# A change to a kernel

A Trainium2 kernel in Tile. Each change is traced through the code before it is run; then its result is given, and at the end why.

## The inputs

From the reference program:

~~~python
D_MODEL = 1024
BATCH = 1
SEQ = 128
DEPTH = 2
DEC_BATCH = 1
DEC_SEQ = 256
PAST_LEN = 128
GRID_W = 64
HEAD_DIM = 64
NA_HEADS = 4
NA_WIN_ROWS = 8
NA_WIN_COLS = 16
DIFF_HEADS = 4
DIFF_QK_DIM = 32
DIFF_V_DIM = 64
MLA_HEADS = 4
MLA_NOPE = 64
MLA_ROPE = 32
MLA_V = 64
MLA_KV_RANK = 128
SGU_GROUPS = 4
SGU_GROUP_DIM = 64
SGU_CHUNK = 128
D_FF = 4 * D_MODEL
ROPE_BASE = 10000.0
QBLOCK = 128
EPS = 1e-6
NEG_INF = -1e30
WIDTH_A = NA_HEADS * HEAD_DIM
WIDTH_B = DIFF_HEADS * DIFF_V_DIM
WIDTH_C = MLA_HEADS * MLA_V
WIDTH_D = SGU_GROUPS * SGU_GROUP_DIM
MIX_WIDTH = WIDTH_A + WIDTH_B + WIDTH_C + WIDTH_D
DIFF_QK_W = DIFF_HEADS * 2 * DIFF_QK_DIM
MLA_Q_W = MLA_HEADS * (MLA_NOPE + MLA_ROPE)
IN_SPLITS = (WIDTH_A, WIDTH_A, WIDTH_A, DIFF_QK_W, DIFF_QK_W, WIDTH_B,
             MLA_Q_W, MLA_KV_RANK, MLA_ROPE, WIDTH_D, WIDTH_D)
IN_COLS = 3 * WIDTH_A + 2 * DIFF_QK_W + WIDTH_B + MLA_Q_W + MLA_KV_RANK + MLA_ROPE + 2 * WIDTH_D
_first_inputs = setup_inputs
~~~

The reference program's inputs, by name, type and shape:

~~~text
x_prompt: float32 [1, 128, 1024]
x_sample: float32 [1, 256, 1024]
cache_na_k: float32 [1, 2, 4, 128, 64]
cache_na_v: float32 [1, 2, 4, 128, 64]
cache_diff_k: float32 [1, 2, 4, 128, 64]
cache_diff_v: float32 [1, 2, 4, 128, 64]
cache_mla_ckv: float32 [1, 2, 128, 128]
cache_mla_kpe: float32 [1, 2, 128, 32]
c: float32 [1, 1024]
c_ctx: float32 [1024]
w_ada: float32 [2, 1024, 6144]
b_ada: float32 [2, 6144]
g_mix: float32 [2, 1024]
g_ffn: float32 [2, 1024]
w_in: float32 [2, 1024, 2592]
w_out: float32 [2, 1024, 1024]
na_rpb: float32 [2, 4, 15, 31]
diff_lq1: float32 [2, 32]
diff_lk1: float32 [2, 32]
diff_lq2: float32 [2, 32]
diff_lk2: float32 [2, 32]
diff_g_subln: float32 [2, 64]
mla_g_ckv: float32 [2, 128]
mla_w_uk: float32 [2, 128, 256]
mla_w_uv: float32 [2, 128, 256]
sgu_g: float32 [2, 4, 64]
sgu_w: float32 [2, 4, 128, 128]
sgu_b: float32 [2, 4, 128]
w_ff1: float32 [2, 1024, 4096]
w_ff2: float32 [2, 4096, 1024]
g_final: float32 [1024]
~~~

## The kernel

This version passes the check below. Parts that the changes do not touch are left out, as marked.

~~~python
import math
from itertools import chain
from contextlib import ExitStack
import numpy as np
import concourse.bass as bass
import concourse.tile as tile
from concourse import mybir
from concourse.masks import make_identity
from concourse._compat import with_exitstack
F32 = mybir.dt.float32
F32R = mybir.dt.float32r
AF = mybir.ActivationFunctionType
ALU = mybir.AluOpType
AX = mybir.AxisListType
PSUM = bass.MemoryType.PSUM
P = 128
L = 2
D = 1024
KD = D // P
TP = 128
TS = 256
T = TP + TS
TX = T + 2
FF = 4096
KF = FF // P
EPS = 1e-6
LAG = 2
FILL_A = (2.9, 0.34)
FILL_B = (4.5, 0.34)
FILL_C = (2.5, 0.7)
GRID_W = 64
NBT = 13
NV1 = 512
NV2 = 416
SC_A = 64.0 ** -0.5
SC_B = 32.0 ** -0.5
SC_C = 96.0 ** -0.5
GELU_C = 2.0 * math.sqrt(2.0 / math.pi)
GELU_A = 0.044715
_SMALL = [
    ("lam", 128), ("sgu_b", 256), ("sgu_w", 512), ("na_v", 256), ("diff_v", 256),
    ("ckv", 128), ("kpe", 128), ("w_uk", 256), ("w_uv", 256),
]
SM = {}
_o = 0
for _n, _w in _SMALL:
    SM[_n] = (_o, _o + _w)
    _o += _w
SMW = _o
_VEC = [("m", 16)] + [
    (f"{n}{l}", w) for l in range(L)
    for n, w in (("b_ada", 48), ("g_mix", 8), ("g_ffn", 8), ("g_sub", 1), ("g_ckv", 1), ("sgu_g", 2))
] + [("g_final", 8)]
VC = {}
_o = 0
# ... lines 56 to 58 left out
VCW = _o
_GLOBAL = [
# ... lines 61 to 63 left out
GL = {}
# ... lines 65 to 68 left out
GLW = _o
@with_exitstack
def hybrid_step(ctx: ExitStack, tc: tile.TileContext, I, O):
    nc = tc.nc
    const = ctx.enter_context(tc.tile_pool(name="const", bufs=1))
    lay = ctx.enter_context(tc.tile_pool(name="lay", bufs=2))
    wp = ctx.enter_context(tc.tile_pool(name="wp", bufs=1))
    act = ctx.enter_context(tc.tile_pool(name="act", bufs=1))
    wk = ctx.enter_context(tc.tile_pool(name="wk", bufs=2))
    ps = ctx.enter_context(tc.tile_pool(name="ps", bufs=1, space=PSUM))
    uid = [0]
    def nm(s):
        uid[0] += 1
        return f"{s}_{uid[0]}"
    def sb(pool, shape, tag, bufs=None, dt=F32):
        return pool.tile(shape, dt, name=nm(tag), tag=tag, bufs=bufs)
    def pst(tag, bufs, shape=(P, 512)):
        return ps.tile(list(shape), F32, name=nm(tag), tag=tag, bufs=bufs)
    def ps_mm():
        return pst("mm", 2)
    def ps_ada():
        return pst("ada", 1)
    def ps_s():
        return pst("s", 2)
    def ps_t():
        return pst("t", 2)
    def ps_o():
        return pst("o", 1)
    PAIRS = 24
    def pair(shape=(P, 2, T), dt=F32):
        n = shape[1] * shape[2]
        t = act.tile([P, n], dt, name=nm("pair"), tag="pair", bufs=PAIRS, padded_shape=[P, 2 * TX])
        return t.rearrange("p (a b) -> p a b", a=shape[1])
    def hiloX():
        t = pair([P, 2, TX], F32R)
        return t[:, 0, :], t[:, 1, :]
    def hilo():
        t = pair(dt=F32R)
        return t[:, 0, :], t[:, 1, :]
    nc.scalar.preload_act_table_set("natural_log_exp_and_others")
    vec = const.tile([P, VCW], F32, name="vec")
    nc.sync.dma_start(vec, I["vec"])
    x = const.tile([P, KD, T], F32, name="x")
    nc.sync.dma_start(x[:, 0:2, :], I["x"][:, 0:2, :])
    gl = const.tile([P, GLW], F32, name="gl")
    def V(n):
        a, b = VC[n]
        return vec[:, a:b]
    def G(n):
        a, b = GL[n]
        return gl[:, a:b]
    ident = const.tile([P, P], F32, name="ident")
    make_identity(nc, ident)
    ones = const.tile([P, P], F32, name="ones")
    nc.vector.memset(ones, 1.0)
    ones64 = const.tile([P, P], F32, name="ones64")
# ... lines 125 to 127 left out
    eps_t = const.tile([P, 1], F32, name="eps_t")
    nc.vector.memset(eps_t, EPS)
    mT = V("m").rearrange("p (k v) -> p k v", v=2)
    sT = const.tile([P, KD, 32], F32, name="sT")
    nc.vector.memset(sT, 0.0)
    sig = const.tile([P, KD, 2], F32, name="sig")
    nc.vector.tensor_scalar_max(sig, mT, -80.0)
    nc.scalar.activation(sig, sig, AF.Exp, scale=-1.0)
# ... lines 136 to 140 left out
    def load_layer(l):
        t = sb(lay, [P, SMW], "small", 1)
        nc.sync.dma_start(t, I["small"][l])
        small_sb[l] = t
    def S(l, n):
        a, b = SM[n]
        return small_sb[l][:, a:b]
    def load_raw(src, n):
        raw = wp.tile([P, n], F32, name=nm("raw"), tag="raw", bufs=7, padded_shape=[P, 1024])
        nc.sync.dma_start(raw, src)
        return raw
    def load_split(src, n, pool=False):
        raw = load_raw(src, n)
        hi = wp.tile([P, n], F32R, name=nm("whi"), tag="whi", bufs=4, padded_shape=[P, 1024])
        lo = wp.tile([P, n], F32R, name=nm("wlo"), tag="wlo", bufs=4, padded_shape=[P, 1024])
        nc.scalar.copy(hi, raw)
        (nc.gpsimd if pool else nc.vector).tensor_sub(lo, raw, hi.bitcast(F32))
        return hi, lo
    def split(src, hi, lo):
        nc.scalar.copy(hi, src)
        nc.vector.tensor_sub(lo, src, hi.bitcast(F32))
    def mm3(out, l, r, start, stop):
        nc.tensor.matmul(out, lhsT=l[0], rhs=r[0], start=start, stop=False)
        nc.tensor.matmul(out, lhsT=l[0], rhs=r[1], start=False, stop=False)
        nc.tensor.matmul(out, lhsT=l[1], rhs=r[0], start=False, stop=stop)
    E = {}
    todo = []
    def fill(n=1):
        for _ in range(n):
            while todo:
                try:
                    next(todo[0])
                    break
                except StopIteration:
                    todo.pop(0)
    def ada_done(l, g):
        while (l, g) not in E:
            fill()
        return E[l, g]
    def ada(l, g):
        acc = ps_ada()
        for k in range(KD):
            raw = [load_raw(I["w_ada"][l, g, k, h], 1024) for h in range(2)]
            for j in range(4):
                nc.tensor.matmul(
                    acc[32 * j:32 * j + 32, :],
                    lhsT=sT[:, k, :],
                    rhs=raw[j // 2][:, (j % 2) * 512:(j % 2) * 512 + 512],
                    start=(k == 0), stop=(k == KD - 1),
                )
            yield
        e = sb(wk, [P, 512], "pc", 3)
        nc.scalar.copy(e, acc)
        tp = ps_t()
        for b in range(4):
            nc.tensor.transpose(tp[:, b * P:(b + 1) * P], e[:, b * P:(b + 1) * P], ident)
        eT = sb(lay, [P, 16, 2], f"eT{g}")
        bias = V(f"b_ada{l}")[:, 16 * g:16 * g + 16]
        nc.vector.tensor_tensor(
            eT.rearrange("p (j b) v -> p j b v", j=4),
            tp.rearrange("p (b j q) -> p j b q", b=4, j=4)[:, :, :, 0:2],
            bias.rearrange("p (j b o) -> p j b o", j=4, o=1).to_broadcast([P, 4, 4, 2]),
            ALU.add,
        )
        E[l, g] = eT
    def silu_rows():
        t = sb(act, [P, 2 * D], "kC", 1)
        nc.sync.dma_start(t, I["m_rows"])
        for c in range(0, 2 * D, 512):
            u = sb(wk, [P, 512], "pc", 3)
            nc.vector.tensor_scalar_max(u, t[:, c:c + 512], -40.0)
            nc.scalar.activation(u, u, AF.Exp, scale=-1.0)
            nc.scalar.activation(u, u, AF.Ln, bias=1.0)
            nc.scalar.activation(u, u, AF.Exp, scale=-1.0)
            nc.vector.tensor_mul(t[:, c:c + 512], t[:, c:c + 512], u)
        return t
# ... lines 217 to 230 left out
    def ada_quarter(q):
        acc = ps_ada()
        for c in range(4):
            raw = load_raw(I["w_ada0"][q, c], 1024)
            for i in range(2):
                k = 2 * c + i
                for j in range(4):
                    nc.tensor.matmul(
                        acc[32 * j:32 * j + 32, 0:P], lhsT=sT[:, k, :],
                        rhs=raw[:, i * 512 + j * P:i * 512 + (j + 1) * P],
                        start=(k == 0), stop=(k == KD - 1),
                    )
        e = sb(wk, [P, 512], "pc", 3)[:, 0:P]
        nc.scalar.copy(e, acc[:, 0:P])
        tp = ps_t()
        nc.tensor.transpose(tp[:, 0:P], e, ident)
        eT = sb(lay, [P, 2, 2, 2], "eTq", 4)
        bias = V("b_ada0")[:, 0:16].rearrange("p (s k o) -> p s k o", s=2, o=1)
        nc.vector.tensor_tensor(
            eT, tp[:, 0:P].rearrange("p (s k q) -> p s k q", s=2, k=2)[:, :, :, 0:2],
            bias[:, :, 2 * q:2 * q + 2, :].to_broadcast([P, 2, 2, 2]), ALU.add,
        )
        return eT
    def gain(scale, g):
        n = scale.shape[1]
        t = sb(lay, [P, KD, 2], "gain", 5)[:, 0:n, :]
        nc.vector.scalar_tensor_tensor(
            t, scale, 1.0, g.rearrange("p (k o) -> p k o", o=1).to_broadcast([P, n, 2]),
            ALU.add, ALU.mult,
        )
        return t
    def rsqrt(a, n, shape, tag, bufs=1):
        y = sb(wk, shape, tag, bufs)
        v = sb(wk, shape, tag + "v", 1)
        nc.scalar.activation(y, a, AF.Ln, scale=1.0 / n, bias=eps_t)
        nc.scalar.activation(y, y, AF.Exp, scale=-0.5)
        nc.vector.tensor_scalar(v, a, 1.0 / n, EPS, ALU.mult, ALU.add)
        nc.vector.tensor_mul(v, v, y)
        nc.vector.scalar_tensor_tensor(v, v, -0.5, y, ALU.mult, ALU.mult)
        nc.vector.scalar_tensor_tensor(y, v, 1.5, y, ALU.add, ALU.mult)
        return y
    def sq_add(acc, k):
        if k == 0:
            nc.scalar.activation(acc, x[:, 0, :], AF.Square)
            return
        s = sb(wk, [P, T], "h", 2)
        nc.scalar.activation(s, x[:, k, :], AF.Square)
        nc.vector.tensor_add(acc, acc, s)
    def x_rstd(acc):
        r = ps_t()
        nc.tensor.matmul(r[:, 0:T], lhsT=ones, rhs=acc, start=True, stop=True)
        return rsqrt(r[:, 0:T], float(D), [P, T], "xr", 2)
    def norm_h(k, rstd, gn, sh):
        h = sb(wk, [P, T], "h", 2)
        nc.gpsimd.tensor_mul(h, x[:, k, :], rstd)
        for v, (a, b) in enumerate(((0, TP), (TP, T))):
            nc.vector.tensor_scalar(
                h[:, a:b], h[:, a:b], gn[:, v:v + 1], sh[:, v:v + 1], ALU.mult, ALU.add
            )
        hi, lo = hilo()
        split(h, hi, lo)
        return hi, lo
    def gained(k, gn, sh):
        t = sb(wk, [P, TX], "rl", 2)
        for v, (a, b) in enumerate(((0, TP), (TP, T))):
            nc.vector.tensor_scalar_mul(t[:, a:b], x[:, k, a:b], gn[:, v:v + 1])
        nc.vector.tensor_copy(t[:, T:TX], sh)
        hi, lo = hiloX()
        split(t, hi, lo)
        return hi, lo
    def gelu(src, n):
        both = pair([P, 2, n])
        xs, t = both[:, 0, :], both[:, 1, :]
        nc.scalar.copy(xs, src)
        nc.scalar.activation(t, src, AF.Square)
        nc.vector.tensor_scalar(t, t, GELU_C * GELU_A, GELU_C, ALU.mult, ALU.add)
        nc.gpsimd.tensor_mul(t, t, xs)
        nc.vector.tensor_scalar_max(t, t, -40.0)
        nc.scalar.activation(t, t, AF.Exp, scale=-1.0)
        nc.scalar.activation(t, t, AF.Ln, bias=1.0)
        nc.scalar.activation(t, t, AF.Exp, scale=-1.0)
        return xs, t
    def rope(src, scale, out):
        raw = sb(wk, [P, TS], "rraw")
        nc.scalar.activation(raw, src, AF.Copy, scale=scale)
        rot = sb(wk, [P, TS], "rrot")
        nc.vector.stream_shuffle(rot, raw, [i ^ 8 for i in range(32)])
        nc.gpsimd.tensor_mul(raw, raw, G("cos"))
        nc.vector.tensor_mul(rot, rot, G("sin"))
        nc.vector.tensor_add(out, raw, rot)
    def proj_T(l, b, hs):
        w = load_split(I["w_inT"][l, b], 1024, b % 2)
        acc = ps_mm()
        for k in range(KD):
            mm3(acc[:, 0:T], [t[:, k * P:(k + 1) * P] for t in w], hs[k], k == 0, k == KD - 1)
            yield
        return acc
    def proj_V(l, part, hs):
        name, n, per = (("w_inV1", NV1, 2), ("w_inV2", NV2, 2))[part]
        acc = [ps_mm(), ps_mm(), ps_o()]
        for kk in range(KD // per):
            w = load_split(I[name][l, kk], per * n)
            for i in range(per):
                k = kk * per + i
                for t in range(3):
                    a = [q[:, t * P:(t + 1) * P] for q in hs[k]]
                    b = [q[:, i * n:(i + 1) * n] for q in w]
                    mm3(acc[t][:, 0:n], a, b, k == 0, k == KD - 1)
                    yield
        return acc
    def finish(g):
        while True:
            try:
                next(g)
            except StopIteration as e:
                return e.value
    def place(h):
        return 2 * (h % 2) + h // 2
    def soft_ctx(scores):
# ... lines 350 to 352 left out
        for i in range(2):
            s2 = ps_s()
            for j in range(2):
                scores(s2[:, j * P:(j + 1) * P], 2 * j + i)
# ... lines 357 to 368 left out
    def bc4(a):
        return a.rearrange("p (h o) -> p h o", o=1).to_broadcast([P, 4, TP])
    def soft_lat(s, nmx=None, scalar=None, p=None):
        if nmx is None:
            nmx = sb(wk, [P, 1], "nmx", 4)
            nc.vector.tensor_reduce(nmx, s, AX.X, ALU.max, negate=True)
        if p is None:
            p = sb(wk, [P, T], "pl", 4)
        sm = sb(wk, [P, 1], "sm", 4)
        nc.scalar.activation(p, s, AF.Exp, bias=nmx, accum_out=sm)
        nc.vector.reciprocal(sm, sm)
        if scalar is not None:
            nc.vector.tensor_mul(sm, sm, scalar)
        return p, sm
    def tr_ctx(p):
        tp = ps_t()
        for h in range(4):
            nc.tensor.transpose(tp[:, h * P:(h + 1) * P], p[:, h, :], ident)
        pT = sb(wk, [P, 4, TP], "pcT", 1)
        nc.scalar.copy(pT, tp.rearrange("p (h q) -> p h q", h=4))
        return pT
    def tr_lat(p, pT, qt):
        tp = ps_t()
        for c in range(3):
            nc.tensor.transpose(tp[:, c * P:(c + 1) * P], p[:, c * P:(c + 1) * P], ident)
        eng = nc.vector.tensor_copy if qt else nc.scalar.copy
        eng(pT[:, :, qt * P:(qt + 1) * P], tp[:, 0:T].rearrange("p (c q) -> p c q", c=3))
    def new_pT():
        return pair([P, 3, TS])
    def pv(acc, b, pTc, pTl, vc, vl):
        for i in range(2):
            nc.tensor.matmul(acc[64 * i:64 * i + 64, 0:TP], lhsT=vc(2 * b + i),
                             rhs=pTc[:, place(2 * b + i), :], start=True, stop=True)
        for c in range(3):
            for i in range(2):
                nc.tensor.matmul(acc[64 * i:64 * i + 64, TP:T], lhsT=vl(c, 2 * b + i),
                                 rhs=pTl[i][:, c, :], start=(c == 0), stop=(c == 2))
    def attend(ctx, lat, vc, vl, put, work, plan):
# ... lines 407 to 409 left out
        def between():
            n = step[0]
            step[0] += 1
            for _ in range(int((n + 1) * pieces) - int(n * pieces)):
                next(work, None)
            fill(int((n + 1) * ada_at) - int(n * ada_at))
        def ctx_steps():
            g = ctx
            while True:
                try:
                    next(g)
                except StopIteration as e:
                    return e.value
                between()
        pTc = ctx_steps()
        units = [(h, qt) for h in range(4) for qt in range(2)]
        done, pTs = {}, {}
        for n in range(len(units) + LAG + 1):
            if n < len(units):
                done[n] = lat(*units[n])
            between()
            if 0 <= n - LAG < len(units):
                h, qt = units[n - LAG]
                if qt == 0:
                    pTs[h] = new_pT()
                tr_lat(done.pop(n - LAG), pTs[h], qt)
            m = n - LAG - 1
            if m >= 0 and m % 4 == 3:
                b = m // 4
                o = ps_o()
                pv(o, b, pTc, [pTs[2 * b], pTs[2 * b + 1]], vc, vl)
                put(b, o)
        for _ in work:
            pass
    acc = sb(wk, [P, T], "acc", 1)
    for l in range(L):
        lam_init = 0.8 - 0.6 * math.exp(-0.3 * l)
        accs = [ps_mm(), ps_mm(), ps_s(), ps_s()]
        ws = []
        mod, hx = [], []
        for q in range(4):
            if l == 0:
                eq = ada_quarter(q)
                if q < 3:
                    nc.sync.dma_start(x[:, 2 * q + 2:2 * q + 4, :], I["x"][:, 2 * q + 2:2 * q + 4, :])
                gq = gain(eq[:, 1], V("g_mix0")[:, 2 * q:2 * q + 2])
                mod += [(gq[:, i, :], eq[:, 0, i, :]) for i in range(2)]
            elif q == 0:
                mod = [(g1[:, k, :], e0[:, k, :]) for k in range(KD)]
            if q == 0 and l == 0:
                ws = [load_split(I["w_inT"][l, b], 1024, b % 2) for b in range(4)]
            for k in (2 * q, 2 * q + 1):
                if l == 0:
                    hx.append(gained(k, *mod[k]))
                    sq_add(acc, k)
                else:
                    hx.append(hx1[k])
            for b in range(4 if l == 0 else 0):
                for k in (2 * q, 2 * q + 1):
                    mm3(accs[b][:, 0:TX], [t[:, k * P:(k + 1) * P] for t in ws[b]], hx[k], k == 0, k == KD - 1)
        for b in range(4 if l else 0):
            w = load_split(I["w_inT"][l, b], 1024, b % 2)
            for k in range(KD):
                mm3(accs[b][:, 0:TX], [t[:, k * P:(k + 1) * P] for t in w], hx[k], k == 0, k == KD - 1)
        rstd = x_rstd(acc)
        todo.append(ada(l, 1))
        todo.append(ada(l, 2))
        kfA = pair()
        nc.sync.dma_start(kfA[:, :, 0:TP], I["kc"][l, 0])
        qA = pair()
        kA = sb(act, [P, 2, TP], "kp", 1)
        for b in range(4):
            a = accs[b]
            sc = SC_A if b < 2 else 1.0
            sh = sb(wk, [P, 2], "rb", 2)
            nc.vector.tensor_scalar_mul(sh, a[:, T:TX], sc)
            t = sb(wk, [P, TX], "rl", 2)[:, 0:T]
            nc.vector.scalar_tensor_tensor(t, a[:, 0:T], sc, rstd, ALU.mult, ALU.mult)
            to = (qA[:, b, 0:TP], qA[:, b, TP:T]) if b < 2 else (kA[:, b - 2, :], kfA[:, b - 2, TP:T])
            for v, (c, d) in enumerate(((0, TP), (TP, T))):
                nc.scalar.activation(to[v], t[:, c:d], AF.Identity, bias=sh[:, v:v + 1])
        hs = [norm_h(k, rstd, *mod[k]) for k in range(KD)]
        nc.sync.dma_start(O["na_k"][l], kA)
        accs = finish(proj_V(l, 0, hs))
        if l == 0:
            load_layer(0)
            nc.sync.dma_start(gl, I["glob"])
        vA, vB = pair([P, 3, 256]), pair([P, 3, 256])
        for t in range(3):
            nc.scalar.copy(vA[:, t, :], accs[t][:, 0:256])
            nc.vector.tensor_copy(vB[:, t, :], accs[t][:, 256:512])
        nc.sync.dma_start(O["v"][l, 0], vA[:, 0, :])
        nc.sync.dma_start(O["v"][l, 1], vB[:, 0, :])
        bias = [pair() for _ in range(4)]
        for h in range(4):
            nc.gpsimd.memset(bias[h][:, :, 0:TP], 0.0)
            nc.sync.dma_start(bias[h][:, :, TP:T], I["bias"][l, h])
        oall = [None] * 8
        def put_o(k, src):
            hi, lo = hilo()
            split(src, hi, lo)
            oall[k] = (hi, lo)
        lt = sb(wk, [P, 2, 32], "lt", 1)
        lv = S(l, "lam").rearrange("p (a b d) -> p a b d", a=2, b=2)
        nc.vector.tensor_mul(lt, lv[:, :, 0, :], lv[:, :, 1, :])
        le = sb(wk, [P, 2], "le", 1)
        nc.vector.tensor_reduce(le, lt, AX.X, ALU.add)
        nc.scalar.activation(le, le, AF.Exp)
        nlam = sb(wk, [P, 1], "nlam", 2)
        nc.vector.scalar_tensor_tensor(
            nlam, le[:, 1:2], -lam_init, le[:, 0:1], ALU.add, ALU.subtract
        )
        kfB = pair()
        nc.sync.dma_start(kfB[:, :, 0:TP], I["kc"][l, 1])
        qB = pair()
        kB = sb(act, [P, 2, TP], "kp", 1)
        def proj_B():
            for b in range(2):
                a = yield from proj_T(l, 4 + b, hs)
                nc.scalar.activation(qB[:, b, 0:TP], a[:, 0:TP], AF.Copy, scale=SC_B)
                rope(a[:, TP:T], SC_B, qB[:, b, TP:T])
            for b in range(2):
                a = yield from proj_T(l, 6 + b, hs)
                nc.scalar.copy(kB[:, b, :], a[:, 0:TP])
                rope(a[:, TP:T], 1.0, kfB[:, b, TP:T])
            nc.sync.dma_start(O["diff_k"][l], kB)
        C = {}
        def tokens():
            ckvT = sb(act, [P, 512], "ckvT", 1)
            kC = C["k"] = sb(act, [96, 4, 512], "kC", 1)
            nc.vector.tensor_copy(ckvT[:, TP:2 * TP], S(l, "ckv"))
            nc.vector.tensor_copy(
                kC[64:96, :, TP:2 * TP],
                S(l, "kpe")[64:96, :].rearrange("p (o k) -> p o k", o=1).to_broadcast([32, 4, P]),
            )
            accs = yield from proj_V(l, 1, hs)
            vg = C["vg"] = pair([P, 3, 256])
            stage = []
            for t in range(3):
                a = accs[t]
                cs = sb(wk, [P, P], "cs", 3)
                ss1 = sb(wk, [P, 1], "ss1", 3)
                nc.scalar.activation(cs, a[:, 256:384], AF.Square, accum_out=ss1)
                rs = rsqrt(ss1, float(P), [P, 1], "cr", 3)
                nc.vector.tensor_scalar_mul(cs, a[:, 256:384], rs)
                k4 = sb(wk, [P, 96], "k4", 3)
                nc.gpsimd.memset(k4[:, 0:64], 0.0)
                kr = k4[:, 64:96]
                nc.vector.tensor_copy(kr, a[:, 384:416])
                if t == 0:
                    nc.sync.dma_start(O["kpe"][l], kr)
                else:
                    c = G("cost")[:, (t - 1) * 32:t * 32]
                    s = G("sint")[:, (t - 1) * 32:t * 32].rearrange("p (a b c) -> p a b c", a=2, b=2)
# ... lines 564 to 570 left out
                xs, sg = gelu(a[:, 0:256], 256)
                stage.append((cs, k4, xs, sg))
                yield
            for t in range(3):
                cs, k4, xs, sg = stage[t]
                at = (0, 256, 384)[t]
                tp = ps_t()
                nc.tensor.transpose(tp[:, 0:P], cs, ident)
                nc.tensor.transpose(tp[0:96, P:2 * P], k4, ident)
                nc.vector.tensor_scalar_mul(ckvT[:, at:at + P], tp[:, 0:P], V(f"g_ckv{l}"))
                nc.scalar.copy(
                    kC[64:96, :, at:at + P],
                    tp[64:96, P:2 * P].rearrange("p (o k) -> p o k", o=1).to_broadcast([32, 4, P]),
                )
                nc.vector.tensor_mul(xs, xs, sg)
                nc.gpsimd.tensor_mul(sg, xs, xs)
                s4_ = sb(wk, [P, 4], "gs4")
                nc.vector.tensor_reduce(s4_, sg.rearrange("p (g c) -> p g c", g=4), AX.X, ALU.add)
# ... lines 589 to 592 left out
                )
                yield
            nc.sync.dma_start(O["ckv"][l], ckvT[:, 0:P])
            vCp = C["vp"] = sb(act, [P, 256], "vCp", 1)
            vC = C["v"] = pair([P, 3, 256])
            for b in range(2):
                a = ps_mm()
                nc.tensor.matmul(a, lhsT=S(l, "w_uk")[:, b * P:(b + 1) * P], rhs=ckvT, start=True, stop=True)
                nc.scalar.copy(kC[0:64, 2 * b, :], a[0:64, :])
                nc.vector.tensor_copy(kC[0:64, 2 * b + 1, :], a[64:128, :])
                yield
            for c in range(2):
                a = ps_mm()
                for i in range(2):
                    nc.tensor.matmul(a[:, 256 * i:256 * i + 256],
                                     lhsT=ckvT[:, (2 * c + i) * P:(2 * c + i + 1) * P],
                                     rhs=S(l, "w_uv"), start=True, stop=True)
                if c == 0:
                    nc.vector.tensor_copy(vCp, a[:, 0:256])
                    nc.vector.tensor_copy(vC[:, 0, :], a[:, 256:512])
                else:
                    nc.vector.tensor_copy(vC[:, 1:3, :], a.rearrange("p (i n) -> p i n", i=2))
                yield
        def proj_C():
            qC = C["q"] = [pair() for _ in range(2)]
            a = yield from proj_T(l, 10, hs)
            for h in range(4):
                nc.scalar.activation(qC[h // 2][64:96, h % 2, 0:TP], a[32 * h:32 * h + 32, 0:TP], AF.Copy, scale=SC_C)
            qP = sb(wk, [P, TS], "rraw")
            rope(a[:, TP:T], SC_C, qP)
            for h in range(4):
                nc.vector.tensor_copy(qC[h // 2][64:96, h % 2, TP:T], qP[32 * h:32 * h + 32, :])
            for b in range(2):
                a = yield from proj_T(l, 8 + b, hs)
                nc.scalar.activation(qC[b][0:64, 0, :], a[0:64, 0:T], AF.Copy, scale=SC_C)
                nc.vector.tensor_scalar_mul(qC[b][0:64, 1, :], a[64:128, 0:T], SC_C)
        def group_D():
            for b in range(2):
                a = yield from proj_T(l, 11 + b, hs)
                us, sg = gelu(a[:, 0:T], T)
                yield
                nc.vector.tensor_mul(us, us, sg)
                o = ps_mm()
                for c in range(3):
                    for i in range(2):
                        g = 2 * b + i
                        nc.tensor.matmul(o[64 * i:64 * i + 64, c * P:(c + 1) * P],
                                         lhsT=C["vg"][:, c, 64 * g:64 * g + 64],
                                         rhs=S(l, "sgu_w")[:, g * P:(g + 1) * P], start=True, stop=True)
                m = sb(wk, [P, T], "h", 2)
                nc.vector.scalar_tensor_tensor(
                    m.rearrange("p (c q) -> p c q", c=3), o[:, 0:T].rearrange("p (c q) -> p c q", c=3),
                    V(f"sgu_g{l}")[:, b:b + 1],
                    S(l, "sgu_b")[:, b * P:(b + 1) * P].rearrange("p (o q) -> p o q", o=1).to_broadcast([P, 3, P]),
                    ALU.mult, ALU.add,
                )
                nc.vector.tensor_mul(m, m, us)
                put_o(6 + b, m)
                yield
        out_acc = sb(wk, [P, T], "acc", 1)
        hs2 = []
        M = {}
        def residual(acc_ps, m, gate):
            for v, (a, b) in enumerate(((0, TP), (TP, T))):
                nc.vector.scalar_tensor_tensor(
                    x[:, m, a:b], acc_ps[:, a:b], gate[:, m, v:v + 1], x[:, m, a:b], ALU.mult, ALU.add
                )
        def out_block(m):
            w = load_split(I["w_out"][l, m], 1024, m % 2)
            a = ps_mm()
            for k in (0, 1, 2, 3, 6, 7, 4, 5):
                mm3(a[:, 0:T], [t[:, k * P:(k + 1) * P] for t in w], oall[k], k == 0, k == 5)
                if k != 5:
                    yield
            residual(a, m, M["e1"][:, 0:8, :])
            hs2.append(gained(m, M["g2"][:, m, :], M["e1"][:, 8 + m, :]))
            sq_add(out_acc, m)
        outs = [out_block(m) for m in range(KD)]
        def ctx_A(out, h):
            r = slice(64 * (h % 2), 64 * (h % 2) + 64)
            nc.tensor.matmul(out, lhsT=qA[r, h // 2, 0:TP], rhs=kA[r, h // 2, :], start=True, stop=True)
        def ctx_1(scores):
            p, sm = soft_ctx(scores)
            yield
            nc.vector.tensor_mul(p, p, bc4(sm))
            yield
            return tr_ctx(p)
        def lat_A(h, qt):
            b, r = h // 2, slice(64 * (h % 2), 64 * (h % 2) + 64)
            s = ps_s()
            nc.tensor.matmul(s[:, 0:T], lhsT=qA[r, b, TP + qt * P:TP + (qt + 1) * P],
                             rhs=kfA[r, b, :], start=True, stop=True)
            p = sb(wk, [P, T], "pl", 4)
            mx = sb(wk, [P, 1], "nmx", 4)
# ... lines 687 to 703 left out
                def ctx_B(out, h):
                    r0 = 64 * (h % 2) + 32 * i
                    nc.tensor.matmul(out, lhsT=qB[r0:r0 + 32, h // 2, 0:TP], rhs=kB[r0:r0 + 32, h // 2, :],
                                     start=True, stop=True, tile_position=(r0, 0))
# ... lines 708 to 716 left out
        def lat_B(h, qt):
            b, pr = h // 2, []
            for j in range(2):
                r0 = 64 * (h % 2) + 32 * j
                s = ps_s()
                nc.tensor.matmul(s[:, 0:T], lhsT=qB[r0:r0 + 32, b, TP + qt * P:TP + (qt + 1) * P],
                                 rhs=kfB[r0:r0 + 32, b, :], start=True, stop=True, tile_position=(r0, 0))
                pr.append(soft_lat(s[:, 0:T], scalar=nlam if j else None))
            (p1, r1), (p2, r2) = pr
            nc.vector.tensor_scalar_mul(p2, p2, r2)
            nc.vector.scalar_tensor_tensor(p1, p1, r1, p2, ALU.mult, ALU.add)
            return p1
        oB = pair()
        def put_B(b, o):
            nc.scalar.copy(oB[:, b, :], o[:, 0:T])
            q = sb(wk, [P, T], "h", 2)
            nc.gpsimd.tensor_mul(q, oB[:, b, :], oB[:, b, :])
            r = ps_t()
            nc.tensor.matmul(r[:, 0:T], lhsT=ones64, rhs=q, start=True, stop=True)
            rs = rsqrt(r[:, 0:T], 64.0, [P, T], "xr", 2)
            gB = sb(wk, [P, 1], "gB")
            nc.vector.tensor_scalar_mul(gB, V(f"g_sub{l}"), 1.0 - lam_init)
            nc.vector.scalar_tensor_tensor(oB[:, b, :], oB[:, b, :], gB, rs, ALU.mult, ALU.mult)
            put_o(2 + b, oB[:, b, :])
# ... lines 741 to 746 left out
        def ctx_C(out, h):
            nc.tensor.matmul(out, lhsT=C["q"][h // 2][0:96, h % 2, 0:TP], rhs=C["k"][:, h, 0:TP],
                             start=True, stop=True)
        def lat_C(h, qt):
            qs = slice(TP + qt * P, TP + (qt + 1) * P)
            s = ps_s()
            nc.tensor.matmul(s[:, 0:T], lhsT=C["q"][h // 2][0:96, h % 2, qs], rhs=C["k"][:, h, TP:512],
                             start=True, stop=True)
            p, sm = soft_lat(s[:, 0:T])
            nc.vector.tensor_scalar_mul(p, p, sm)
            return p
        def early():
            for n in range(12):
                next(outs[n // 6])
                yield
        attend(
            ctx_1(ctx_C), lat_C, lambda h: C["vp"][:, 64 * h:64 * h + 64],
# ... lines 764 to 768 left out
        e2 = ada_done(l, 2)
        M["g2"] = gain(e2[:, 0:8, :], V(f"g_ffn{l}"))
        for g in outs:
            for _ in g:
                pass
        acc, hs = out_acc, hs2
        rstd = x_rstd(acc)
        acc = sb(wk, [P, T], "acc", 1)
        for half in range(2):
            hid = []
            for m in range(KF // 2):
                w = load_split(I["w_ff1"][l, half * (KF // 2) + m], 1024)
                a = ps_mm()
                for k in range(KD):
                    mm3(a[:, 0:TX], [t[:, k * P:(k + 1) * P] for t in w], hs[k], k == 0, k == KD - 1)
                r = sb(wk, [P, TX], "rl", 2)[:, 0:T]
                bias = sb(wk, [P, 2], "rb", 2)
                nc.vector.tensor_copy(bias, a[:, T:TX])
                nc.vector.tensor_mul(r, a[:, 0:T], rstd)
                for v, (c, d) in enumerate(((0, TP), (TP, T))):
                    nc.scalar.activation(r[:, c:d], r[:, c:d], AF.Relu, bias=bias[:, v:v + 1])
                hi, lo = hilo()
                nc.scalar.activation(hi, r, AF.Square)
                nc.gpsimd.tensor_mul(r, r, r)
                nc.vector.tensor_sub(lo, r, hi.bitcast(F32))
                hid.append((hi, lo))
                if l + 1 < L:
                    if half == 0 and m == 3:
                        rows = silu_rows()
                        junk = sb(lay, [P, SMW], "small", 1)
                        todo.append(ada_rows(rows, junk))
                    fill(m % 3 == 2)
            for m in range(KD):
                a = ps_mm()
                for q in range(2):
                    w = load_split(I["w_ff2"][l, half, m, q], 1024, q)
                    for i in range(8):
                        k = 8 * q + i
                        mm3(a[:, 0:T], [t[:, i * P:(i + 1) * P] for t in w], hid[k], k == 0, k == 15)
                residual(a, m, e2[:, 8:16, :])
                if half == 0:
                    fill()
                else:
                    if l + 1 < L:
                        if m == 0:
                            e0 = ada_done(1, 0)
                            load_layer(1)
                            g1 = gain(e0[:, 8:16, :], V(f"g_mix{l + 1}"))
                            hx1 = []
                        hx1.append(gained(m, g1[:, m, :], e0[:, m, :]))
                    if m < KD - 1 or l + 1 < L:
                        sq_add(acc, m)
    gf = V("g_final")
    last = sb(wk, [P, T], "h", 2)
    nc.scalar.activation(last, x[:, KD - 1, :], AF.Square)
    r = ps_t()
    nc.tensor.matmul(r[:, 0:T], lhsT=ones, rhs=acc, start=True, stop=False)
    nc.tensor.matmul(r[:, 0:T], lhsT=ones, rhs=last, start=False, stop=True)
    rstd = rsqrt(r[:, 0:T], float(D), [P, T], "xr", 2)
    for k in range(KD):
        y = pair([P, 1, T])[:, 0, :]
        if k % 3 == 2:
            nc.scalar.activation(y, x[:, k, :], AF.Copy, scale=gf[:, k:k + 1])
            nc.gpsimd.tensor_mul(y, y, rstd)
        else:
            nc.vector.scalar_tensor_tensor(y, x[:, k, :], gf[:, k:k + 1], rstd, ALU.mult, ALU.mult)
        (nc.sync if k % 2 else nc.scalar).dma_start(O["y"][k], y)
def _blocks(w, kt, mt):
    n = w.shape[0]
    return np.ascontiguousarray(
        w.reshape(n, kt, P, mt, P).transpose(0, 3, 2, 1, 4)
    ).reshape(n, mt, P, kt * P)
def _rope_tables():
    freqs = 10000.0 ** (-np.arange(8, dtype=np.float64) / 8)
    t = np.arange(TS)
    ang = np.concatenate(
        [(t // GRID_W)[:, None] * freqs] * 2 + [(t % GRID_W)[:, None] * freqs] * 2, axis=1
    )
    sign = np.where(np.arange(32) % 16 < 8, -1.0, 1.0)
    return np.cos(ang), np.sin(ang) * sign
def _na_index():
    q = np.arange(TS)
    r, c = q // GRID_W, q % GRID_W
    c0 = np.clip(c - 8, 0, GRID_W - 16)
    win = (c[None, :] >= c0[:, None]) & (c[None, :] < c0[:, None] + 16)
    dcol = np.clip(c[None, :] - c[:, None], -15, 15) + 15
    drow = r[None, :] - r[:, None] + 7
    return drow, dcol, win
def kernel(**inputs):
    import concourse.bacc as bacc
    from concourse.bass_utils import run_bass_kernel_spmd
    A = {k: np.asarray(v) for k, v in inputs.items()}
    f = np.float32
    in_ = {}
    xx = np.concatenate([A["x_prompt"][0], A["x_sample"][0]], axis=0)
    in_["x"] = np.ascontiguousarray(xx.T.reshape(KD, P, T).transpose(1, 0, 2))
    def feat(v):
        return v.reshape(-1, P).T
    cos, sin = _rope_tables()
    rep = lambda a: np.tile(a.T, (4, 1)).astype(f)
    glob = np.zeros((P, GLW), f)
    def put(d, arr, n, v):
        a, b = d[n]
        arr[:, a:b] = v.reshape(P, b - a)
    vec = np.zeros((P, VCW), f)
    m = np.stack([feat(A["c_ctx"]), feat(A["c"][0])], axis=2)
    put(VC, vec, "m", m)
    put(VC, vec, "g_final", feat(A["g_final"]))
    put(GL, glob, "cos", rep(cos))
    put(GL, glob, "sin", rep(sin))
    put(GL, glob, "cost", np.ascontiguousarray(cos.reshape(2, P, 32).transpose(1, 0, 2)).astype(f))
    put(GL, glob, "sint", np.ascontiguousarray(sin.reshape(2, P, 32).transpose(1, 0, 2)).astype(f))
    in_["glob"] = glob
    small = np.zeros((L, P, SMW), f)
    for l in range(L):
# ... lines 884 to 888 left out
        put(VC, vec, f"g_sub{l}", np.tile(A["diff_g_subln"][l], 2))
        put(VC, vec, f"g_ckv{l}", A["mla_g_ckv"][l])
        put(VC, vec, f"sgu_g{l}", feat(A["sgu_g"][l].reshape(-1)))
        lam = np.concatenate([A[n][l] for n in ("diff_lq1", "diff_lk1", "diff_lq2", "diff_lk2")])
        put(SM, s, "lam", np.broadcast_to(lam, (P, 128)))
        b = np.repeat(A["sgu_b"][l], 64, axis=0).reshape(2, P, P)
        put(SM, s, "sgu_b", np.ascontiguousarray(b.transpose(1, 0, 2)))
        put(SM, s, "sgu_w", np.ascontiguousarray(A["sgu_w"][l].transpose(2, 0, 1)))
        put(SM, s, "na_v", np.ascontiguousarray(A["cache_na_v"][0, l].transpose(1, 0, 2)))
        put(SM, s, "diff_v", np.ascontiguousarray(A["cache_diff_v"][0, l].transpose(1, 0, 2)))
        put(SM, s, "ckv", np.ascontiguousarray(A["cache_mla_ckv"][0, l].T))
        put(SM, s, "kpe", np.tile(A["cache_mla_kpe"][0, l].T, (4, 1)))
        put(SM, s, "w_uk", A["mla_w_uk"][l])
        put(SM, s, "w_uv", A["mla_w_uv"][l])
    in_["small"] = small
    in_["m_rows"] = np.ascontiguousarray(
        np.broadcast_to(np.concatenate([A["c_ctx"], A["c"][0]]), (P, 2 * D))
    )
    in_["w_adaT"] = np.ascontiguousarray(A["w_ada"][1, :, :2 * D].T).reshape(16, P, D)
    in_["vec"] = vec
    def heads_T(a):
        return a.transpose(0, 1, 3, 2).reshape(L, 2, P, TP).transpose(0, 2, 1, 3)
    in_["kc"] = np.ascontiguousarray(
        np.stack([heads_T(A["cache_na_k"][0]), heads_T(A["cache_diff_k"][0])], axis=1)
    )
    drow, dcol, win = _na_index()
    rpb = A["na_rpb"][:, :, drow, dcol]
    rpb = np.where(win, rpb, f(-1e30)).astype(f)
    in_["bias"] = np.ascontiguousarray(rpb.reshape(L, 4, 2, P, TS).transpose(0, 1, 3, 2, 4))
    w = A["w_ada"][0, :, :2 * D].reshape(4, 2, P, 2, 4, 256).transpose(4, 0, 2, 1, 3, 5)
    in_["w_ada0"] = np.ascontiguousarray(w).reshape(4, 4, P, 1024)
    w = A["w_ada"].reshape(L, KD, P, 3, 2, 1024)
    in_["w_ada"] = np.ascontiguousarray(w.transpose(0, 3, 1, 4, 2, 5))
    wi = A["w_in"]
    o = np.cumsum([0, 256, 256, 256, 256, 256, 256, 384, 128, 32, 256, 256])
    qc = np.arange(o[6], o[7]).reshape(4, 96)
    colsT = np.concatenate([
        np.arange(o[0], o[1]), np.arange(o[1], o[2]), np.arange(o[3], o[4]), np.arange(o[4], o[5]),
        qc[:, :64].reshape(-1), qc[:, 64:].reshape(-1), np.arange(o[9], o[10]),
    ])
    in_["w_inT"] = _blocks(wi[:, :, colsT], KD, NBT)
    def by_k(cols, per):
        v = wi[:, :, cols].reshape(L, KD // per, per, P, len(cols)).transpose(0, 1, 3, 2, 4)
        return np.ascontiguousarray(v).reshape(L, KD // per, P, per * len(cols))
    in_["w_inV1"] = by_k(np.concatenate([np.arange(o[2], o[3]), np.arange(o[5], o[6])]), 2)
    in_["w_inV2"] = by_k(
        np.concatenate([np.arange(o[10], o[11]), np.arange(o[7], o[8]), np.arange(o[8], o[9])]), 2
    )
    in_["w_out"] = _blocks(A["w_out"], KD, KD)
    in_["w_ff1"] = _blocks(A["w_ff1"], KD, KF)
    w2 = A["w_ff2"].reshape(L, 2, 2, 8, P, KD, P).transpose(0, 1, 5, 2, 4, 3, 6)
    in_["w_ff2"] = np.ascontiguousarray(w2).reshape(L, 2, KD, 2, P, 1024)
    outs = {
        "y": (KD, P, T), "na_k": (L, P, 2, TP), "v": (L, 2, TP, 256), "diff_k": (L, P, 2, TP),
        "ckv": (L, P, TP), "kpe": (L, TP, 32),
    }
    nc = bacc.Bacc("TRN2", target_bir_lowering=False, num_devices=1)
    I, O, arrays = {}, {}, {}
    for n, a in in_.items():
        arrays["in_" + n] = a
        I[n] = nc.dram_tensor("in_" + n, a.shape, mybir.dt.from_np(a.dtype), kind="ExternalInput").ap()
    for n, s in outs.items():
        O[n] = nc.dram_tensor("out_" + n, s, F32, kind="ExternalOutput").ap()
    with tile.TileContext(nc) as tc:
        hybrid_step(tc, I, O)
    res = run_bass_kernel_spmd(nc, [arrays], core_ids=[0]).results[0]
    R = {n: np.asarray(res["out_" + n]) for n in outs}
    y = R["y"].reshape(D, T).T
    c = np.ascontiguousarray
    def un_T(a):
        return c(a.transpose(0, 2, 1, 3).reshape(L, 4, 64, TP).transpose(0, 1, 3, 2))[None]
    def un_v(a):
        return c(a.reshape(L, TP, 4, 64).transpose(0, 2, 1, 3))[None]
    return (
        c(y[:TP])[None], c(y[TP:])[None],
        un_T(R["na_k"]), un_v(R["v"][:, 0]), un_T(R["diff_k"]), un_v(R["v"][:, 1]),
        c(R["ckv"].transpose(0, 2, 1))[None], c(R["kpe"])[None],
    )
~~~

## The check

Each version is built for the chip and then run in the instruction-level simulator with its race detector on. The run must end, and the outputs must be finite and agree with the reference within bounds. A version can fail by a data race, a semaphore race, a deadlock, NaN or inf, wrong values, a read of memory that it has not written, or a refusal by the build. The simulator fills memory that was never written with NaN and refuses most reads of bytes that still belong to an earlier tile. Tile gives a tile its slot at its first write; tiles of one tag take their slots in the order in which the code first writes them, while other ready work may be reordered; a deadlock over slots is found when the kernel is built.

## Change 1, to the kernel above

~~~diff
--- before.py
+++ after.py
@@ -25,7 +25,7 @@
 KF = FF // P
 EPS = 1e-6
 LAG = 2
-FILL_A = (2.9, 0.34)
+FILL_A = (1.5, 0.34)
 FILL_B = (4.5, 0.34)
 FILL_C = (2.5, 0.7)
 GRID_W = 64
@@ -310,9 +310,11 @@
         nc.scalar.activation(t, t, AF.Ln, bias=1.0)
         nc.scalar.activation(t, t, AF.Exp, scale=-1.0)
         return xs, t
-    def rope(src, scale, out):
+    def scaled(src, scale):
         raw = sb(wk, [P, TS], "rraw")
         nc.scalar.activation(raw, src, AF.Copy, scale=scale)
+        return raw
+    def rope(raw, out):
         rot = sb(wk, [P, TS], "rrot")
         nc.vector.stream_shuffle(rot, raw, [i ^ 8 for i in range(32)])
         nc.gpsimd.tensor_mul(raw, raw, G("cos"))
@@ -441,59 +443,64 @@
                 put(b, o)
         for _ in work:
             pass
+    ys = []
     acc = sb(wk, [P, T], "acc", 1)
     for l in range(L):
         lam_init = 0.8 - 0.6 * math.exp(-0.3 * l)
-        accs = [ps_mm(), ps_mm(), ps_s(), ps_s()]
-        ws = []
+        accs = [ps_mm(), ps_mm(), ps_s(), ps_s(), ps_o(), ps_t()]
         mod, hx = [], []
-        for q in range(4):
-            if l == 0:
+        if l == 0:
+            for q in range(4):
                 eq = ada_quarter(q)
+                gq = gain(eq[:, 1], V("g_mix0")[:, 2 * q:2 * q + 2])
+                mod += [(gq[:, i, :], eq[:, 0, i, :]) for i in range(2)]
+                ws = [load_split(I["w_inQ"][q, c], 768, c) for c in range(2)]
                 if q < 3:
                     nc.sync.dma_start(x[:, 2 * q + 2:2 * q + 4, :], I["x"][:, 2 * q + 2:2 * q + 4, :])
-                gq = gain(eq[:, 1], V("g_mix0")[:, 2 * q:2 * q + 2])
-                mod += [(gq[:, i, :], eq[:, 0, i, :]) for i in range(2)]
-            elif q == 0:
-                mod = [(g1[:, k, :], e0[:, k, :]) for k in range(KD)]
-            if q == 0 and l == 0:
-                ws = [load_split(I["w_inT"][l, b], 1024, b % 2) for b in range(4)]
-            for k in (2 * q, 2 * q + 1):
-                if l == 0:
-                    hx.append(gained(k, *mod[k]))
-                    sq_add(acc, k)
-                else:
-                    hx.append(hx1[k])
-            for b in range(4 if l == 0 else 0):
-                for k in (2 * q, 2 * q + 1):
-                    mm3(accs[b][:, 0:TX], [t[:, k * P:(k + 1) * P] for t in ws[b]], hx[k], k == 0, k == KD - 1)
-        for b in range(4 if l else 0):
-            w = load_split(I["w_inT"][l, b], 1024, b % 2)
-            for k in range(KD):
-                mm3(accs[b][:, 0:TX], [t[:, k * P:(k + 1) * P] for t in w], hx[k], k == 0, k == KD - 1)
+                for i in range(2):
+                    hx.append(gained(2 * q + i, *mod[2 * q + i]))
+                    sq_add(acc, 2 * q + i)
+                for b in range(6):
+                    for i in range(2):
+                        k, at = 2 * q + i, (2 * (b % 3) + i) * P
+                        mm3(accs[b][:, 0:TX], [t[:, at:at + P] for t in ws[b // 3]], hx[k], k == 0, k == KD - 1)
+            nc.sync.dma_start(gl, I["glob"])
+        else:
+            mod = [(g1[:, k, :], e0[:, k, :]) for k in range(KD)]
+            hx = hx1
+            for b in range(6):
+                w = load_split(I["w_inT"][l, b], 1024, b % 2)
+                for k in range(KD):
+                    mm3(accs[b][:, 0:TX], [t[:, k * P:(k + 1) * P] for t in w], hx[k], k == 0, k == KD - 1)
         rstd = x_rstd(acc)
         todo.append(ada(l, 1))
         todo.append(ada(l, 2))
         kfA = pair()
         nc.sync.dma_start(kfA[:, :, 0:TP], I["kc"][l, 0])
-        qA = pair()
+        qA, qB = pair(), pair()
         kA = sb(act, [P, 2, TP], "kp", 1)
-        for b in range(4):
+        for b in range(6):
             a = accs[b]
-            sc = SC_A if b < 2 else 1.0
+            sc = (SC_A, 1.0, SC_B)[b // 2]
             sh = sb(wk, [P, 2], "rb", 2)
             nc.vector.tensor_scalar_mul(sh, a[:, T:TX], sc)
             t = sb(wk, [P, TX], "rl", 2)[:, 0:T]
             nc.vector.scalar_tensor_tensor(t, a[:, 0:T], sc, rstd, ALU.mult, ALU.mult)
-            to = (qA[:, b, 0:TP], qA[:, b, TP:T]) if b < 2 else (kA[:, b - 2, :], kfA[:, b - 2, TP:T])
+            if b < 2:
+                to = qA[:, b, 0:TP], qA[:, b, TP:T]
+            elif b < 4:
+                to = kA[:, b - 2, :], kfA[:, b - 2, TP:T]
+            else:
+                to = qB[:, b - 4, 0:TP], sb(wk, [P, TS], "rraw")
             for v, (c, d) in enumerate(((0, TP), (TP, T))):
                 nc.scalar.activation(to[v], t[:, c:d], AF.Identity, bias=sh[:, v:v + 1])
+            if b >= 4:
+                rope(to[1], qB[:, b - 4, TP:T])
         hs = [norm_h(k, rstd, *mod[k]) for k in range(KD)]
         nc.sync.dma_start(O["na_k"][l], kA)
         accs = finish(proj_V(l, 0, hs))
         if l == 0:
             load_layer(0)
-            nc.sync.dma_start(gl, I["glob"])
         vA, vB = pair([P, 3, 256]), pair([P, 3, 256])
         for t in range(3):
             nc.scalar.copy(vA[:, t, :], accs[t][:, 0:256])
@@ -521,17 +528,12 @@
         )
         kfB = pair()
         nc.sync.dma_start(kfB[:, :, 0:TP], I["kc"][l, 1])
-        qB = pair()
         kB = sb(act, [P, 2, TP], "kp", 1)
         def proj_B():
             for b in range(2):
-                a = yield from proj_T(l, 4 + b, hs)
-                nc.scalar.activation(qB[:, b, 0:TP], a[:, 0:TP], AF.Copy, scale=SC_B)
-                rope(a[:, TP:T], SC_B, qB[:, b, TP:T])
-            for b in range(2):
                 a = yield from proj_T(l, 6 + b, hs)
                 nc.scalar.copy(kB[:, b, :], a[:, 0:TP])
-                rope(a[:, TP:T], 1.0, kfB[:, b, TP:T])
+                rope(scaled(a[:, TP:T], 1.0), kfB[:, b, TP:T])
             nc.sync.dma_start(O["diff_k"][l], kB)
         C = {}
         def tokens():
@@ -619,7 +621,7 @@
             for h in range(4):
                 nc.scalar.activation(qC[h // 2][64:96, h % 2, 0:TP], a[32 * h:32 * h + 32, 0:TP], AF.Copy, scale=SC_C)
             qP = sb(wk, [P, TS], "rraw")
-            rope(a[:, TP:T], SC_C, qP)
+            rope(scaled(a[:, TP:T], SC_C), qP)
             for h in range(4):
                 nc.vector.tensor_copy(qC[h // 2][64:96, h % 2, TP:T], qP[32 * h:32 * h + 32, :])
             for b in range(2):
@@ -818,6 +820,12 @@
                         hx1.append(gained(m, g1[:, m, :], e0[:, m, :]))
                     if m < KD - 1 or l + 1 < L:
                         sq_add(acc, m)
+                    if l + 1 == L and m < 3:
+                        if m % 2 == 0:
+                            ys.append(pair())
+                        nc.scalar.activation(
+                            ys[m // 2][:, m % 2, :], x[:, m, :], AF.Copy, scale=V("g_final")[:, m:m + 1]
+                        )
     gf = V("g_final")
     last = sb(wk, [P, T], "h", 2)
     nc.scalar.activation(last, x[:, KD - 1, :], AF.Square)
@@ -825,14 +833,18 @@
     nc.tensor.matmul(r[:, 0:T], lhsT=ones, rhs=acc, start=True, stop=False)
     nc.tensor.matmul(r[:, 0:T], lhsT=ones, rhs=last, start=False, stop=True)
     rstd = rsqrt(r[:, 0:T], float(D), [P, T], "xr", 2)
-    for k in range(KD):
-        y = pair([P, 1, T])[:, 0, :]
-        if k % 3 == 2:
-            nc.scalar.activation(y, x[:, k, :], AF.Copy, scale=gf[:, k:k + 1])
-            nc.gpsimd.tensor_mul(y, y, rstd)
-        else:
-            nc.vector.scalar_tensor_tensor(y, x[:, k, :], gf[:, k:k + 1], rstd, ALU.mult, ALU.mult)
-        (nc.sync if k % 2 else nc.scalar).dma_start(O["y"][k], y)
+    for n, ks in enumerate(((3, 4), (5, 6), (7,))):
+        y = pair()
+        for i, k in enumerate(ks):
+            nc.vector.scalar_tensor_tensor(y[:, i, :], x[:, k, :], gf[:, k:k + 1], rstd, ALU.mult, ALU.mult)
+        (nc.sync if n % 2 else nc.scalar).dma_start(
+            O["y"][:, ks[0]:ks[-1] + 1, :], y[:, 0:len(ks), :]
+        )
+    for n, ks in enumerate(((0, 1), (2,))):
+        y = ys[n]
+        for i, k in enumerate(ks):
+            nc.gpsimd.tensor_mul(y[:, i, :], y[:, i, :], rstd)
+        nc.sync.dma_start(O["y"][:, ks[0]:ks[-1] + 1, :], y[:, 0:len(ks), :])
 def _blocks(w, kt, mt):
     n = w.shape[0]
     return np.ascontiguousarray(
@@ -927,6 +939,8 @@
         qc[:, :64].reshape(-1), qc[:, 64:].reshape(-1), np.arange(o[9], o[10]),
     ])
     in_["w_inT"] = _blocks(wi[:, :, colsT], KD, NBT)
+    q = wi[0][:, colsT[:768]].reshape(4, 2, P, 2, 3, P).transpose(0, 3, 2, 4, 1, 5)
+    in_["w_inQ"] = np.ascontiguousarray(q).reshape(4, 2, P, 768)
     def by_k(cols, per):
         v = wi[:, :, cols].reshape(L, KD // per, per, P, len(cols)).transpose(0, 1, 3, 2, 4)
         return np.ascontiguousarray(v).reshape(L, KD // per, P, per * len(cols))
@@ -939,7 +953,7 @@
     w2 = A["w_ff2"].reshape(L, 2, 2, 8, P, KD, P).transpose(0, 1, 5, 2, 4, 3, 6)
     in_["w_ff2"] = np.ascontiguousarray(w2).reshape(L, 2, KD, 2, P, 1024)
     outs = {
-        "y": (KD, P, T), "na_k": (L, P, 2, TP), "v": (L, 2, TP, 256), "diff_k": (L, P, 2, TP),
+        "y": (P, KD, T), "na_k": (L, P, 2, TP), "v": (L, 2, TP, 256), "diff_k": (L, P, 2, TP),
         "ckv": (L, P, TP), "kpe": (L, TP, 32),
     }
     nc = bacc.Bacc("TRN2", target_bir_lowering=False, num_devices=1)
@@ -953,7 +967,7 @@
         hybrid_step(tc, I, O)
     res = run_bass_kernel_spmd(nc, [arrays], core_ids=[0]).results[0]
     R = {n: np.asarray(res["out_" + n]) for n in outs}
-    y = R["y"].reshape(D, T).T
+    y = R["y"].transpose(2, 1, 0).reshape(T, D)
     c = np.ascontiguousarray
     def un_T(a):
         return c(a.transpose(0, 2, 1, 3).reshape(L, 4, 64, TP).transpose(0, 1, 3, 2))[None]
~~~

### Trace

1. The diff, hunk by hunk.
 - `FILL_A` goes from 2.9 to 1.5: fewer work pieces per attention step.
 - `rope` loses its scaling copy, which becomes `scaled`. Tags `rraw`, `rrot`.
 - The projection start: `accs` grows from 4 to 6 banks (`mm` x2, `s` x2, `o`, `t`). Layer 0 reads the new `w_inQ`. The `gl` load moves up.
 - The epilogue runs six blocks. `qB` is allocated earlier and blocks 4 and 5 go through `rope`.
 - `proj_B` keeps only the key blocks 6 and 7. `proj_C` calls `rope(scaled(...))`.
 - The last layer fills `ys` for m = 0..2. The final loop writes pairs, and `O["y"]` becomes (P, KD, T).
 - Host: `w_inQ` is built, and the y shape and transpose change.

2. PSUM banks. The pool holds mm 2, ada 1, s 2, t 2, o 1, which is 8 banks, and the change adds no tag. Can the `t` tag starve? `accs[5]` is created first but is written only after `ada_quarter(0)` has written its `tp`.
 - Trip q=0: `tp` takes one t slot and its reader is the `tensor_tensor` into `eT`. Then `accs[5]` takes the other slot at its first mm3 with k=0.
 - Trip q=1: the new `tp` needs a slot. The first `tp` is free after its `tensor_tensor`, which depends on nothing later.
 - Trips q=2 and 3 reuse that same slot, provided slots come from a free pool and not by strict rotation. Tile's allocation is from the free pool. The `pair` tag also mixes long-lived tiles such as `hs` with short ones, so rotation is not what it relies on.
 - After the loop, `x_rstd` takes the slot of the q=3 `tp`. `accs[5]` waits for `rstd`, and `rstd` needs only the free slot. There is no cycle.

3. Bank `o`. `accs[4]` is read in the epilogue at b=4. The next user is `proj_V`'s `ps_o()`, whose first write follows those reads in code order. The epilogue reads need `rstd` and SBUF slots, not `proj_V`. In layer 1 the earlier `o`, `s` and `t` tiles have all had their readers in code before the six groups. The slots are released.

4. Accumulation flags. Per the Trainium skill's PSUM page, a `first_mm` matmul clears bits over its whole bank on the quadrants it writes. In layer 0 six groups are open at once, interleaved over q. Each tile is a full bank of (P, 512) fp32, so no start in one group touches another. Start is at k=0 with the first mm3 matmul, stop at k=7 with the third. Each output is 386 columns, below 512.

5. Weight layout of `w_inQ`. `wi[0][:, colsT[:768]]` is (1024, 768), reshaped to (q4, i2, P, half2, b3, col128). Transpose (0,3,2,4,1,5) gives (q, half, P, b, i, col), flattened to 768 per row.
 - The device takes `ws[b // 3]` and `at = (2*(b%3)+i)*P`. For b=0, i=0: 0. For b=4, i=1: half 1, at = (2+1)*128 = 384, which is b%3=1, i=1. For b=5, i=1: at = 640, ending at 768.
 - The row is k*128+p with k=2q+i, matching `hx[k]`. Columns 0..767 of `colsT` are the A queries, the A keys and the B queries, matching blocks 0..5 of `w_inT`. Values agree.
 - `load_split` with n=768 fits the padded 1024. Two `whi` and `wlo` slots per trip, out of 4. `raw` has 7, and each raw tile dies at its split or at its matmuls.

6. x loads. `x[:, 2:4]` is now requested after the q=0 weight DMAs and is read by `gained(2, ...)` in trip q=1. Trip q=2 loads `x[:, 6:8]`, read in q=3. Every read has its write before it in code, and Tile places the waits.

7. `gl`. The new `rope` at b=4 reads `G("cos")` and `G("sin")`. In layer 0 the DMA `nc.sync.dma_start(gl, I["glob"])` stands right after the q loop, before the epilogue. Had it stayed after `proj_V` this read would have met unwritten bytes. The moved line closes that.

8. The arithmetic for B queries. `sc` for b=4,5 is `(SC_A, 1.0, SC_B)[2]` = SC_B. `t` = a*SC_B*rstd, and the bias `sh` = a[:, T:TX]*SC_B. Since `gained` carries gn*x in 0..383 and the shifts in columns 384, 385, the sum equals SC_B times the projection of `norm_h`. Context goes to `qB[:, b-4, 0:TP]` and the latent half to the `rraw` tile [P, 256], with t[:, 128:384] also 256 wide. The rotation comes after the bias, as it should.
 - `rope` reads `raw` in the shuffle, then multiplies it in place on GpSimd. The write after read is between tracked tiles. Both operands are SBUF, so the GpSimd operation is legal. `rraw` and `rrot` have two slots each, and each pair dies at the final add.

9. `proj_C`: `qP` and the tile in `scaled` share `rraw`. `scaled` writes first, then `qP` is written by the add. Two slots suffice, since the tiles of key blocks 6 and 7 are long read.

10. `pair` slots, 24. At layer 0's epilogue: hx 8, kfA, qA, qB, then hs 8, at most 19. hx is finished by then. Later: hs 8, kfA, qA, qB, vA, vB, bias 4, kfB, which is 18. `qB` was formerly first written at the end of the first projection in attention A, about three steps in; `pTs` starts at n=2. The early allocation therefore adds one tile only where the count is low. At the layer boundary hid 16 plus hx1 8 is 24, and `qB` takes its slot after the hid reads, which do not depend on it. No cycle appears.

11. `FILL_A`. `proj_B` has 16 yields instead of 32. Attention A has 11 loop steps plus the context steps, so about 13*1.5 ≈ 19 pieces. Lines of `attend` are left out, but `for _ in work: pass` drains any rest, and `next(work, None)` tolerates exhaustion. Key blocks 6 and 7 and the `diff_k` store remain.

12. `ys`. At l=1, half=1, m=0 appends `ys[0]`, m=1 fills its second half, m=2 appends `ys[1]` and fills index 0. `residual(a, m, ...)` with half=1 is the last write of `x[:, m, :]`, and it stands above. Live: hid 16 plus 2, and hs2 is finished. `ys[1][:, 1]` is never written. Is it read? For n=1, `ks` is (2,), the multiply covers i=0 and the DMA takes `y[:, 0:1, :]`, so no.

13. Output coverage: (3,4), (5,6), (7), (0,1), (2) give all eight. For (7,), `y[:, 0:1]` only is written and sent. Shapes are [P, len, T] on both sides. On the host, transpose(2,1,0) gives (T, KD, P), and reshape gives feature k*128+p, as in `x`.

14. Weighing. No printed place gives a fault. The riskiest new access is the long hold of a `t` bank by `accs[5]` while `ada_quarter` and `x_rstd` cycle through the other. It is closed by the `tensor_tensor` into `eT`, which frees that other slot each trip. The `gl` read is closed by its moved load. The forecast is a pass, with the remaining doubt on slot behaviour.

Verdict before the run: it passes the check (chance of passing: 88 in 100).

### Result

The version passed the check.

## Why change 1 passed

A near version read memory that it had not written, or went out of bounds:

~~~text
RuntimeError: Attempt to read data for sbuf tensor gl_78 (id: 8) accessed memory that's uninitialized
~~~

From that version to this one:

~~~diff
--- before.py
+++ after.py
@@ -465,4 +465,5 @@
                         k, at = 2 * q + i, (2 * (b % 3) + i) * P
                         mm3(accs[b][:, 0:TX], [t[:, at:at + P] for t in ws[b // 3]], hx[k], k == 0, k == KD - 1)
+            nc.sync.dma_start(gl, I["glob"])
         else:
             mod = [(g1[:, k, :], e0[:, k, :]) for k in range(KD)]
@@ -501,5 +502,4 @@
         if l == 0:
             load_layer(0)
-            nc.sync.dma_start(gl, I["glob"])
         vA, vB = pair([P, 3, 256]), pair([P, 3, 256])
         for t in range(3):
~~~

The easiest place to break was the rotary table. In layer 0 the B-query blocks now leave the first projection epilogue through `rope(to[1], qB[:, b - 4, TP:T])`. `rope` reads `G("cos")` and `G("sin")`, both slices of `gl`. Before the change, the first `rope` came in `proj_B`, after `proj_V(l, 0, hs)`, so a `gl` load placed after that projection was early enough.

The near version kept `nc.sync.dma_start(gl, I["glob"])` there, behind the new reads at b = 4 and 5. Tile derives waits from the accesses in code order, so a read traced before its only write has nothing to wait for. The message names exactly this tensor: `gl_78 ... accessed memory that's uninitialized`. It does not name the reading instruction; the `nc.gpsimd.tensor_mul(raw, raw, G("cos"))` or the `G("sin")` multiply at b = 4 is the likely one.

The passing version puts the load at the end of the layer 0 branch, ahead of the epilogue, so each `rope` has a write to depend on. The rule comes from the check (no read of unwritten memory), together with the code order.

The six accumulation groups hold too: each has its own PSUM tile, and one `t` slot stays free for `ada_quarter` and `x_rstd`.

The trace in hindsight. The forecast was right. Step 7 decided it: it found the early `G("cos")` read, named the moved load, and predicted the near version's failure. The recounts hold: 8 PSUM banks, 386 columns, weight offsets 384 and 640, 19 and 18 `pair` tiles, 16 yields in `proj_B`.

Step 14 ranked the `t` bank above the `gl` read, while the recorded failure was `gl`. Step 11 and the "about three steps in" of step 10 rest on the left-out plan lines of `attend`. Step 2 relied on slots coming from a free pool. The pass settles that this version builds without a slot deadlock and gives right values in the simulator; behaviour on the chip is not run.

To carry over. When a helper that reads a constant table is called earlier than before, find the table's load and check that it stands in the code before the first such call in the first layer.
